# A change to a kernel

A Trainium2 kernel in raw Bass. Each change is traced through the code before it is run; then its result is given, and at the end why.

## The inputs

From the reference program:

~~~python
D_MODEL = 1024
BATCH = 1
SEQ = 512
DEPTH = 2
DEC_BATCH = 8
DEC_SEQ = 1
PAST_LEN = 4096
PAGE_SIZE = 128
N_AB = (DEPTH + 1) // 2
N_C = DEPTH // 2
EPS = 1e-6
D_A = D_MODEL // 2
CONV_W = 31
H_B = 4
D_BV = D_MODEL // 2
D_BK = D_BV // 2
DK_B = D_BK // H_B
DV_B = D_BV // H_B
GATE_RANK = 16
GATE_TAU = 16.0
GLA_CHUNK = 64
D_IN_AB = 2 * D_A + 2 * D_BK + 2 * D_BV + GATE_RANK
H_C = 16
D_NOPE = 64
D_ROPE = 32
D_V = 64
R_Q = 384
R_KV = 256
D_IN_C = R_Q + R_KV + D_ROPE
ROPE_BASE = 10000.0
MLA_SCALE = (D_NOPE + D_ROPE) ** -0.5
Q_BLOCK = 128
H_P = 8
N_KEYS = 128
N_EXPERTS = N_KEYS * N_KEYS
D_KEY = 256
D_HALF = D_KEY // 2
TOPK = 16
PEER_BLOCK = 128
kernel_name = 'hybrid_conv_gla_mla_peer_step'
~~~

The reference program's inputs, by name, type and shape:

~~~text
x_prompt: float32 [1, 512, 1024]
x_sample: float32 [8, 1, 1024]
cache_ckv: float32 [1, 320, 128, 256]
cache_kpe: float32 [1, 320, 128, 32]
state_conv: float32 [1, 8, 30, 512]
state_gla: float32 [1, 8, 4, 64, 128]
page_table: int32 [8, 32]
ab_norm: float32 [1, 1024]
ab_w_in: float32 [1, 1024, 2576]
conv_w: float32 [1, 31, 512]
conv_b: float32 [1, 512]
conv_ln_g: float32 [1, 512]
conv_ln_b: float32 [1, 512]
gla_w_gate: float32 [1, 16, 256]
gla_b_gate: float32 [1, 256]
gla_head_g: float32 [1, 128]
ab_w_out: float32 [1, 1024, 1024]
c_norm: float32 [1, 1024]
c_w_in: float32 [1, 1024, 672]
c_q_norm: float32 [1, 384]
c_kv_norm: float32 [1, 256]
c_w_q_b: float32 [1, 384, 1536]
c_w_uk: float32 [1, 256, 16, 64]
c_w_uv: float32 [1, 256, 16, 64]
c_w_out: float32 [1, 1024, 1024]
ffn_norm: float32 [2, 1024]
peer_w_q: float32 [2, 1024, 2048]
peer_keys: float32 [2, 8, 2, 128, 128]
peer_u: float32 [2, 16384, 1024]
peer_v: float32 [2, 16384, 1024]
final_norm: float32 [1024]
~~~

## The kernel

This version passes the check below. Parts that the changes do not touch are left out, as marked.

~~~python
from contextlib import ExitStack
import itertools
import numpy as np
import concourse.bass as bass
from concourse import mybir
F32 = mybir.dt.float32
I32 = mybir.dt.int32
U32 = mybir.dt.uint32
ALU = mybir.AluOpType
ACT = mybir.ActivationFunctionType
AX = mybir.AxisListType
D_MODEL, SEQ, DEC_BATCH, PAST_LEN, PAGE = 1024, 512, 8, 4096, 128
# ... lines 13 to 16 left out
H_C, D_NOPE, D_ROPE, D_V, R_Q, R_KV = 16, 64, 32, 64, 384, 256
# ... lines 18 to 48 left out
def even_layer(nc, w, out, ident, x_sb):
    with ExitStack() as ctx:
        def sb(name, shape, dt=F32):
            return ctx.enter_context(nc.sbuf_tensor("a_" + name, shape, dt))
# ... lines 53 to 160 left out
        def _(sp):
            sp.dma_start(x_sb[:, 0, :], w["x_prompt"][0, 0:128, :]).then_inc(x_in[0], 16)
            sp.dma_start(ident[:], w["ident"]).then_inc(ident_in, 16)
# ... lines 164 to 228 left out
        def _(act):
# ... lines 230 to 268 left out
            def rows_out(t):
                bank = ps[3 - t % 2]
                act.wait_ge(row_ps, t + 1)
                nc.scalar.copy(v[:, t, :], bank[:, 0:512]).then_inc(row_act, 1)
# ... lines 273 to 280 left out
            def bT_out(t):
                act.wait_ge(bT_ps, t + 1)
                nc.scalar.copy(xT[:, 4:8, cols_of(t)], ps[3][:, 512 * (t % 2):512 * (t % 2) + 512].rearrange("p (c n) -> p c n", c=4)).then_inc(bT_ready, 1)
            act.wait_ge(chan_ps, 1)
            nc.scalar.copy(halves(glow[:]), pair(ps[0])).then_inc(chan_act, 1)
            act.wait_ge(chan_ps, 2)
            nc.scalar.copy(halves(kT[:, 0, 0:TOK]), pair(ps[1])).then_inc(chan_act, 1)
# ... lines 288 to 294 left out
            nc.scalar.copy(halves(kT[:, 1, 0:TOK]), pair(ps[0])).then_inc(chan_act, 1)
# ... lines 296 to 320 left out
            nc.scalar.copy(qk_cols(0, 2), ps[0][:, :].rearrange("p (a n) -> p a n", a=2)).then_inc(kdt_ready, 1)
            nc.scalar.copy(k_rows[:], ps[1][:, 0:DK_B]).then_inc(krow_ready, 1)
# ... lines 323 to 326 left out
            nc.scalar.copy(v_smp[:], ps[3][:, 0:128]).then_inc(smp_v, 1)
# ... lines 328 to 336 left out
            nc.scalar.copy(u_rows[:], ps[2][0:PAD, 0:512]).then_inc(tail_ready, 1)
            nc.scalar.copy(us_rows[:], ps[2][0:DEC_BATCH, 512:1024]).then_inc(tail_ready, 1)
# ... lines 339 to 344 left out
            nc.scalar.copy(xT[:, 4:8, SEQ:PADDED], ps[3][:, 512:640].rearrange("p (c n) -> p c n", c=4)).then_inc(bT_ready, 1)
# ... lines 346 to 356 left out
            for j in range(4):
                nc.scalar.copy(y_smp[:, 256 * j:256 * j + 256], ps[0][32 * j:32 * j + DEC_BATCH, 0:256]).then_inc(ys_ready, 1)
        @block.vector
        def _(dve):
# ... lines 361 to 539 left out
            step(nc.vector.tensor_reduce(conv[:, :, SEQ:TOK], ubuf[:], AX.X, ALU.add))
# ... lines 541 to 563 left out
        def _(pe):
            pe.wait_ge(ident_in, 16)
            def turn_rows(t):
# ... lines 567 to 570 left out
                for k in range(KC):
                    last = nc.tensor.transpose(ps[2 + t % 2][:, 128 * k:128 * k + n], xs[0:n, t % 2, 128 * k:128 * k + 128], ident[0:n, 0:n])
# ... lines 573 to 653 left out
            def turn_keys():
                pe.wait_ge(kD_ready, 1)
                pe.wait_ge(lev_used, 15)
                for c in range(NT):
                    for g in range(2):
                        nc.tensor.transpose(ps[0][:, 256 * c + 128 * g:256 * c + 128 * g + 128], kD[:, g, 128 * c:128 * c + 128], ident[:])
                pe.wait_ge(lev_used, 16)
                for h in range(H_B):
                    rows = slice(64 * (h % 2), 64 * (h % 2) + 64)
                    last = nc.tensor.matmul(ps[1][32 * h:32 * h + 32, 0:DK_B], kT[rows, h // 2, SEQ:PADDED], ident[rows, rows], start=True, stop=True)
# ... lines 664 to 684 left out
            def b_transposed(t):
# ... lines 686 to 691 left out
                for c in range(4):
                    at = 512 * (t % 2) + 128 * c
                    last = nc.tensor.transpose(ps[3][:, at:at + 128], b_rows[:, t % 2, 128 * c:128 * c + 128], ident[:])
                last.then_inc(bT_ps, 1)
            def last_rows():
                pe.wait_ge(u_ready, 4)
                pe.wait_ge(row_act, 2 * NT)
                for c in range(4):
                    nc.tensor.transpose(ps[2][0:PAD, 128 * c:128 * c + 128], u[:, c, SEQ:SEQ + PAD], ident[:])
                    last = nc.tensor.transpose(ps[2][0:DEC_BATCH, 512 + 128 * c:512 + 128 * c + 128], u[:, c, PAD + SEQ:PAD + TOK], ident[:])
# ... lines 702 to 724 left out
            def sample_turned():
                pe.wait_ge(smp_b, 1)
                nc.tensor.transpose(ps[3][:, 512:640], b_smp[:], ident[:]).then_inc(bT_ps, 1)
# ... lines 728 to 840 left out
def peer_layer(nc, w, layer, ident, x_sb, out=None):
    with ExitStack() as ctx:
        def sb(name, shape, dt=F32):
            return ctx.enter_context(nc.sbuf_tensor(f"p{layer}_{name}", shape, dt))
        def psum(name, shape):
            return ctx.enter_context(nc.psum_tensor(f"p{layer}_{name}", shape, F32))
# ... lines 847 to 899 left out
        turn = psum("turn", [128, D_MODEL])
# ... lines 901 to 973 left out
        def _(act):
# ... lines 975 to 983 left out
            def xT_out(t):
                act.wait_ge(xT_ps, t + 1)
                nc.scalar.copy(xT[:], turn[:, :].rearrange("p (k n) -> p k n", k=KC)).then_inc(xT_ready, 1)
# ... lines 987 to 991 left out
            def smp_xT_out():
                act.wait_ge(smp_xT_ps, 1)
                act.wait_ge(zeroed, 2)
                src = turn[:, :].rearrange("p (k n) -> p k n", k=KC)[:, :, 0:DEC_BATCH]
                for u in range(2):
                    for twin in range(2):
                        at = DEC_BATCH * u + 16 * twin
                        nc.scalar.copy(xT_smp[:, u, :, at:at + DEC_BATCH], src).then_inc(smp_xT, 1)
            def smp_spread_out():
                act.wait_ge(smp_spread, 1)
                nc.scalar.copy(x_smp[:], turn[:, :]).then_inc(smp_full, 1)
            def q_out(i):
# ... lines 1004 to 1007 left out
                else:
                    nc.scalar.copy(q_rows[:], q_bank[:, 0:D_KEY]).then_inc(q_ready, 1)
            def qT_out(i, dst):
                act.wait_ge(qT_ps, i + 1)
                nc.scalar.copy(dst, q_bank[:, 256:512].rearrange("p (c n) -> p c n", c=2)).then_inc(qT_ready, 1)
            def s_out(m):
# ... lines 1014 to 1016 left out
                nc.scalar.copy(s[:].rearrange("p c n -> p (c n)"), s_bank[:, 0:256]).then_inc(s_ready, 1)
            def smp_s_out():
                act.wait_ge(smp_s_ps, 1)
                nc.scalar.copy(s_smp[:].rearrange("p c n -> p (c n)"), s_bank[:, 0:256]).then_inc(smp_s, 1)
# ... lines 1021 to 1025 left out
            def weigh(slot, gate, unit=ident, n=128):
# ... lines 1027 to 1117 left out
        def _(dve):
# ... lines 1119 to 1125 left out
            def first_tile():
# ... lines 1127 to 1130 left out
                nc.vector.tensor_tensor(xT[:], turn[:, :].rearrange("p (k n) -> p k n", k=KC), bc(gain_col[:].unsqueeze(2), [128, KC, 128]), ALU.mult).then_inc(xT_ready, 1)
# ... lines 1132 to 1173 left out
            def lookup_first(dst):
# ... lines 1175 to 1186 left out
                nc.vector.tensor_reduce(sel[:, :, at], hit[:, :, at, :], AX.X, ALU.add).then_inc(early, 1)
                dve.wait_ge(early, 5)
                nc.vector.scalar_tensor_tensor(out=dst[:, at], in0=sel[:, 0, at], scalar=float(N_KEYS), in1=sel[:, 1, at], op0=ALU.mult, op1=ALU.add).then_inc(routed_early, 1)
            def lookup_second(dst):
# ... lines 1191 to 1202 left out
                nc.vector.tensor_reduce(sel[:, :, at], hit[:, :, at, :], AX.X, ALU.add).then_inc(looked, 1)
                dve.wait_ge(looked, 4)
                nc.vector.scalar_tensor_tensor(out=dst[:, at], in0=sel[:, 0, at], scalar=float(N_KEYS), in1=sel[:, 1, at], op0=ALU.mult, op1=ALU.add).then_inc(routed, 1)
            def lookup(r, dst):
# ... lines 1207 to 1217 left out
                nc.vector.tensor_reduce(sel[:].rearrange("p c k -> p (c k)"), hit[:].rearrange("p c k j -> p (c k) j"), AX.X, ALU.add).then_inc(looked, 1)
# ... lines 1219 to 1329 left out
        def _(pe):
            def transpose_x(t):
# ... lines 1332 to 1337 left out
                for k in range(KC):
                    last = nc.tensor.transpose(turn[:, 128 * k:128 * k + 128], src[:, 128 * k:128 * k + 128], ident[:])
                last.then_inc(xT_ps, 1)
            def smp_transpose_x():
                pe.wait_ge(smp_x, 1)
                pe.wait_ge(xT_ready, SMP_NORM // H_P + 1)
                for k in range(KC):
                    last = nc.tensor.transpose(turn[:, 128 * k:128 * k + DEC_BATCH], x_smp[0:DEC_BATCH, 128 * k:128 * k + 128], ident[0:DEC_BATCH, 0:DEC_BATCH])
                last.then_inc(smp_xT_ps, 1)
            def smp_spread_x():
                pe.wait_ge(smp_xT, 4)
                for b in range(2):
                    last = nc.tensor.matmul(turn[:, 512 * b:512 * b + 512], spread[:], x_smp[0:DEC_BATCH, 512 * b:512 * b + 512], start=True, stop=True)
# ... lines 1351 to 1367 left out
            def transpose_q(i):
                pe.wait_ge(q_ready, i + 1)
                for c in range(2):
                    last = nc.tensor.transpose(q_bank[:, 256 + 128 * c:256 + 128 * c + 128], q_rows[:, 128 * c:128 * c + 128], ident[:])
# ... lines 1372 to 1443 left out
def latent_projections(nc, w, out, ident, x_sb, smp):
    with ExitStack() as ctx:
        def sb(name, shape, dt=F32):
            return ctx.enter_context(nc.sbuf_tensor("c_" + name, shape, dt))
# ... lines 1448 to 1566 left out
        def _(act):
# ... lines 1568 to 1584 left out
            def latent_out(t):
                act.wait_ge(latT_ps, t + 1)
                lat, rope = ps[1][:, 512:768].rearrange("p (c n) -> p c n", c=2), ps[1][:, 768:896]
                if t == NT:
                    nc.scalar.copy(smp["ckvT"][:], lat[:, :, 0:DEC_BATCH])
                    nc.scalar.copy(smp["kpeT"][:], rope[0:32, 0:DEC_BATCH]).then_inc(rope_copied, 2)
                    return
                nc.scalar.copy(ckvT[:, :, cols_of(t)], lat).then_inc(ckvT_ready, 1)
                by_parity = kT.rearrange("p (a o) n -> p o a n", o=2)
                nc.scalar.copy(by_parity[64:128, 0, :, cols_of(t)], bc(rope[64:128].unsqueeze(1), [64, H_C // 2, 128])).then_inc(rope_copied, 1)
                nc.scalar.copy(by_parity[0:64, 1, :, cols_of(t)], bc(rope[0:64].unsqueeze(1), [64, H_C // 2, 128])).then_inc(rope_copied, 1)
            def v_out(t):
                act.wait_ge(v_ps, t + 1)
                nc.scalar.copy(v[:, t, :], ps[1][:, :]).then_inc(v_ready, 1)
            def k_out(g):
                act.wait_ge(k_ps, g + 1)
                nc.scalar.copy(kT[64:128, 4 * g + 1:4 * g + 4:2, :], k_at(g)[64:128, :].rearrange("p (a n) -> p a n", a=2)).then_inc(k_odd, 1)
# ... lines 1602 to 1607 left out
            def weights_out(i):
# ... lines 1609 to 1612 left out
                nc.scalar.copy(p_blocks(h, t), pT_at[i % 2][:, 0:128 * (t + 1)].rearrange("p (b n) -> p b n", n=128)).then_inc(pT_ready, 1)
# ... lines 1614 to 1639 left out
            nc.scalar.copy(smp["qn2"][:], bc(qs[:, :, 0:64].unsqueeze(2), [128, 4, 2, 64])).then_inc(qn_out, 1)
# ... lines 1641 to 1766 left out
        def _(pe):
            def turn_rows(t):
# ... lines 1769 to 1772 left out
                for k in range(KC):
                    last = nc.tensor.transpose(ps[3][:, 128 * k:128 * k + n], xs[0:n, t % 2, 128 * k:128 * k + 128], ident[0:n, 0:n])
# ... lines 1775 to 1786 left out
            def turn_latents(t):
# ... lines 1788 to 1791 left out
                for c in range(3):
                    nc.tensor.transpose(ps[1][:, 128 * c:128 * c + n], cq[0:n, t % 2, 128 * c:128 * c + 128], ident[0:n, 0:n])
                for c in range(2):
                    nc.tensor.transpose(ps[1][:, 512 + 128 * c:512 + 128 * c + n], ckv[0:n, t % 2, 128 * c:128 * c + 128], ident[0:n, 0:n])
                nc.tensor.transpose(ps[1][:, 768:768 + n], kz[0:n, t % 2].rearrange("p r d -> p (r d)"), ident[0:n, 0:n]).then_inc(latT_ps, 1)
# ... lines 1797 to 1852 left out
            def turn_weights(i):
# ... lines 1854 to 1856 left out
                for b in range(i % NT + 1):
                    last = nc.tensor.transpose(pT_at[i % 2][:, 128 * b:128 * b + 128], sm[:, i % 4, 128 * b:128 * b + 128], ident[:])
# ... lines 1859 to 1898 left out
            sample_queries()
            queries(1)
            scores(0)
            scores(1)
            scores(2)
            for i in range(NU):
                h, t = divmod(i, NT)
                if i + 3 < NU:
                    scores(i + 3)
                turn_weights(i)
                if t == 0 and h + 2 < H_C:
                    queries(h + 2)
                if t == 1 and h and h % 2 == 0:
                    weighted(h // 2 - 1)
            weighted(H_C // 2 - 1)
            pe.wait_ge(wout_in, 16)
            for t in range(NT):
                if t >= 2:
                    pe.wait_ge(y_used, t - 1)
                elif t == 0:
                    pe.wait_ge(max_ready, NU)
                for b in range(2):
                    for k in range(KC):
                        if b == 0 and t == 0 and k == KC - 1:
                            pe.wait_ge(o_used, H_C // 2)
                        last = nc.tensor.matmul(ps[t % 2][:, 512 * b:512 * b + 512], oT[:, k, cols_of(t)], w_out[:, k, 512 * b:512 * b + 512], start=(k == 0), stop=(k == KC - 1))
                last.then_inc(y_ps, 1)
def latent_sample(nc, w, ident, x_sb, smp):
    B, NQ = DEC_BATCH, 4
    BUFS, KEYS_8, PIECES = PAST_BUFS, PAST_PIECE, PAST_PIECES
    G = NP // NQ
    M = 2 * H_C
    KEYS = NQ * 128
    TURNS = G // 2 + 2
    HALF = G // 2
    with ExitStack() as ctx:
        def sb(name, shape, dt=F32):
            return ctx.enter_context(nc.sbuf_tensor("d_" + name, shape, dt))
        sem = signals(nc, ctx, "d_")
        w_up = sb("w_up", [128, 2 * H_C * D_V])
        w_ukT = w_up[:, :].rearrange("p (h r) -> p h r", h=H_C // 2)
        w_uv = w_up[:, :].rearrange("p (c n) -> p c n", c=2)
        four = smp["four"]
        fold = sb("fold", [128, 128])
        fold_h = sb("fold_h", [128, H_C])
        one = sb("one", [1, 1])
        past, past_in = smp["past"][:].rearrange("p (b g r) -> p b g r", b=BUFS, g=PIECES), smp["past_in"]
        def latent(b, slot, c=None):
            at, n = (R_KV * (slot % KEYS_8), R_KV) if c is None else (R_KV * (slot % KEYS_8) + 128 * c, 128)
            return past[:, b % BUFS, slot // KEYS_8, at:at + n]
        W_OUT_IN = (B - 3) % BUFS
        w_out = past[:, W_OUT_IN].rearrange("p s r -> p (s r)")[:, 0:KC * D_MODEL].rearrange("p (k n) -> p k n", k=KC)
        qnT = sb("qnT", [128, H_C // 2, B])
        qlT = sb("qlT", [128, 2, B, M])
        qpT = sb("qpT", [128, B, NQ, M])
        qp_self = sb("qp_self", [32, B, M])
        self_s = sb("self_s", [128, B, B])
        ckvT = sb("ckvT", [128, HALF, 2, KEYS])
        turned_c = sb("turned_c", [128, TURNED_BUFS, KEYS_8, R_KV + D_ROPE])
        kpeT = sb("kpeT", [128, HALF, 128])
        sc = sb("sc", [128, 2 * KEYS])
        self_e = sb("self_e", [128, 128])
        pT = sb("pT", [128, G, 128])
        self_pT = sb("self_pT", [128, M])
        m1 = sb("m1", [128, 2])
        mx = sb("mx", [1, M])
        nmx = sb("nmx", [1, 4, M])
        nbias = sb("nbias", [128, 1])
        sums = sb("sums", [128, 3])
        total = sb("total", [128, 1])
        inv = sb("inv", [128, 1])
        o_n = sb("o_n", [128, R_KV])
        olT = sb("olT", [128, 2, H_C, B])
        oT = sb("oT", [128, KC, B])
        y_row = sc[0:B, :]
        turn = [ctx.enter_context(nc.psum_tensor(f"d_turn{i}", [128, 1024], F32)) for i in range(2)]
        s_bank = ctx.enter_context(nc.psum_tensor("d_s", [128, 2 * KEYS], F32))
        m_bank = ctx.enter_context(nc.psum_tensor("d_m", [128, 512], F32))
        o_bank = ctx.enter_context(nc.psum_tensor("d_o", [128, 2 * R_KV], F32))
        m1_row, bias_col, total_cols = m_bank[0:1, 0:128], m_bank[:, 128:129], m_bank[:, 132:135]
# ... lines 1979 to 1984 stand in the diff
            piece = 2 * b + j // 2
            by_slot = turned_c[:, piece % TURNED_BUFS, :, 0:R_KV].rearrange("p g (c s q) -> p c s g q", c=2, s=KEYS_8)
            return by_slot[:, c, NQ * (j % 2):NQ * (j % 2) + NQ]
        def turned_rope(b, j):
            at = R_KV + 16 * (j % 2)
            return turned_c[:, (2 * b + j // 2) % TURNED_BUFS, :, at:at + 16]
        uk_in, fold_in, uv_in, wout_in, consts = sem("uk_in"), sem("fold_in"), sem("uv_in"), sem("wout_in"), sem("consts")
        qnT_ps, qnT_ready, ql_ps, ql_ready, qp_ps, qp_ready, self_ps, self_ready = (sem(n) for n in (
            "qnT_ps", "qnT_ready", "ql_ps", "ql_ready", "qp_ps", "qp_ready", "self_ps", "self_ready"))
        turn_ps, turn_act, turn_dve, s_ps = sem("turn_ps"), sem("turn_act"), sem("turn_dve"), sem("s_ps")
        max_ready, m1_ready, m1T_ps, mx_ready, nmx_ready, bias_ps, bias_ready, e_ready, self_e_ready = (sem(n) for n in (
            "max_ready", "m1_ready", "m1T_ps", "mx_ready", "nmx_ready", "bias_ps", "bias_ready", "e_ready", "self_e_ready"))
        self_turn_ps, self_pT_ready, total_ps, total_ready, inv_ready, o_ps, o_used, fold_ps, olT_ready = (sem(n) for n in (
            "self_turn_ps", "self_pT_ready", "total_ps", "total_ready", "inv_ready", "o_ps", "o_used", "fold_ps", "olT_ready"))
        oT_ps, oT_ready, y_ps, y_rows, y_used = sem("oT_ps"), sem("oT_ready"), sem("y_ps"), sem("y_rows"), sem("y_used")
        turned_in = [[sem(f"turned_in_{by}{i}") for i in range(TURNED_BUFS)] for by in ("sync", "pool")]
        block = ctx.enter_context(nc.Block())
        KPE, PT, LAST = 0, 5, 0
        GROUP_TURN = (1, 2, 3, 4)
        def turn_count(i, b, half):
            return (2 * HALF + 3) * b - 2 * (b > 0) + (1 + half * (b == B) if i == KPE else 2 * i + half)
        def turned(i, b, half=1):
            if i % 2 == 0:
                return turn_dve, 5 * b + (1 if i == KPE else i + half)
            return turn_act, 6 * b - 2 * (b > 0) + i + half
        def bank(i, half):
            return turn[i % 2][:, KEYS * half:KEYS * half + KEYS]
        def weights_use(b):
            return (PT, b + 1) if b + 1 < B else (LAST, B)
        def weights_turned(b):
            return turned(PT, b + 1) if b + 1 < B else turned(1, B)
        @block.sync
        def _(sp):
            sp.dma_start(w_ukT, w["w_ukT"]).then_inc(uk_in, 16)
            sp.dma_start(fold[:], w["fold"]).then_inc(fold_in, 16)
            sp.dma_start(fold_h[:], w["fold_h"]).then_inc(fold_in, 16)
            def load_turned(piece):
                starts = [nc.sync.value_load(smp["turned_ids"][0:1, at:at + 1], min_val=0, max_val=w["cache_turned"].shape[0] - 128)
                          for at in range(KEYS_8 * piece, KEYS_8 * piece + KEYS_8)]
                if piece >= TURNED_BUFS:
                    sp.wait_ge(s_ps, 2 * ((piece - TURNED_BUFS) // 2 + 1))
                for k, row in enumerate(starts):
                    sp.dma_start(turned_c[:, piece % TURNED_BUFS, k, :], w["cache_turned"][bass.ds(row, 128), :]).then_inc(turned_in[0][piece % TURNED_BUFS], 16)
            load_turned(0)
            load_turned(2)
            sp.wait_ge(ql_ps, 1)
            sp.dma_start(w_uv, w["c_w_uv"][0].rearrange("(k p) h n -> p k (h n)", p=128)).then_inc(uv_in, 16)
            for piece in range(4, 2 * B, 2):
                load_turned(piece)
            sp.wait_ge(o_ps, B - 2)
            sp.dma_start(w_out, w["c_w_out"][0].rearrange("(k p) n -> p k n", p=128)).then_inc(wout_in, 16)
        @block.gpsimd
        def _(pool):
            nc.gpsimd.memset(one[:], 1.0).then_inc(consts, 1)
            nc.gpsimd.memset(self_s[:], NEG_MASK).then_inc(consts, 1)
            nc.gpsimd.memset(self_e[:], 0.0).then_inc(consts, 1)
            def gather_turned(piece):
                if piece >= TURNED_BUFS:
                    pool.wait_ge(s_ps, 2 * ((piece - TURNED_BUFS) // 2 + 1))
                for k in range(KEYS_8):
                    at = KEYS_8 * piece + k
                    nc.gpsimd.indirect_dma_start(out=turned_c[:, piece % TURNED_BUFS, k, :], out_offset=None, in_=w["cache_turned"],
                                                 in_offset=bass.IndirectOffsetOnAxis(ap=smp["turned_ids"][:, at:at + 1], axis=0)
                                                 ).then_inc(turned_in[1][piece % TURNED_BUFS], 16)
            gather_turned(1)
            gather_turned(3)
            for b in range(1, B):
                if 2 * b + 3 < 2 * B:
                    gather_turned(2 * b + 3)
                if b + 2 < B:
                    pool.wait_ge(o_ps, b)
                    gather_past(nc, w, smp, b + 2)
        @block.scalar
        def _(act):
            act.wait_ge(qnT_ps, 1)
            for odd in range(2):
                rows = slice(64 * odd, 64 * odd + 64)
                nc.scalar.copy(qnT[rows].rearrange("p (i j) b -> p i j b", j=2),
                               turn[1][rows, 512:1024].rearrange("p (i j o n) -> p o i j n", i=4, j=2, o=2)[:, odd, :, :, 0:B]).then_inc(qnT_ready, 1)
            def latent_queries_out():
                act.wait_ge(ql_ps, 1)
                for twin in range(2):
                    for odd in range(2):
                        nc.scalar.copy(qlT[:, :, :, H_C * twin:H_C * twin + H_C].rearrange("p c b (a o) -> p o c a b", o=2)[:, odd],
                                       s_bank[:, 512 * odd:512 * odd + 128].rearrange("p (c a b) -> p c a b", c=2, a=8)).then_inc(ql_ready, 1)
                act.wait_ge(consts, 3)
            def page_out(b, g):
                for half in range(2):
                    act.wait_ge(turn_ps, turn_count(GROUP_TURN[g], b, half))
# ... lines 2074 to 2080 stand in the diff
                    act.wait_ge(self_turn_ps, b)
                    act.wait_ge(turn_ps, turn_count(*weights_use(b - 1), 1))
                for half in range(2):
                    at = slice(KEYS * half, KEYS * half + KEYS)
                    nc.scalar.activation(sc[:, at], s_bank[:, at], ACT.Exp, bias=nbias[:], scale=MLA_SCALE, accum_out=sums[:, half:half + 1]).then_inc(e_ready, 1)
                nc.scalar.activation(self_e[:, 0:B], self_s[:, b, :], ACT.Exp, bias=nbias[:], scale=MLA_SCALE, accum_out=sums[:, 2:3]).then_inc(self_e_ready, 1)
            def weights_out(b):
                for half in range(2):
                    act.wait_ge(turn_ps, turn_count(*weights_use(b), half))
                    nc.scalar.copy(pT[:, NQ * half:NQ * half + NQ, :].rearrange("p g n -> p (g n)"), bank(1, half)).then_inc(turn_act, 1)
                act.wait_ge(self_turn_ps, b + 1)
                nc.scalar.copy(self_pT[:], self_turned[:, 0:M]).then_inc(self_pT_ready, 1)
            for b in range(B):
                page_out(b, 0)
                if b == 0:
                    latent_queries_out()
                if b:
                    exps(b - 1)
                page_out(b, 2)
                if b:
                    weights_out(b - 1)
            exps(B - 1)
            weights_out(B - 1)
            act.wait_ge(oT_ps, 1)
            nc.scalar.copy(oT[:].rearrange("p k b -> p (k b)"), m_bank[:, 0:64]).then_inc(oT_ready, 1)
            act.wait_ge(y_ps, 1)
            for j in range(4):
                nc.scalar.copy(y_row[:, 256 * j:256 * j + 256], turn[0][32 * j:32 * j + B, 0:256]).then_inc(y_rows, 1)
        @block.vector
        def _(dve):
            dve.wait_ge(qp_ps, 1)
            src = turn[1][:, 0:512].rearrange("p (h n) -> p n h", h=H_C)[:, 0:B]
            for twin in range(2):
                at = slice(H_C * twin, H_C * twin + H_C)
                nc.vector.tensor_copy(qp_self[:, :, at], src[0:32]).then_inc(qp_ready, 1)
                nc.vector.tensor_tensor(qpT[:, :, :, at], bc(src.unsqueeze(2), [128, B, NQ, H_C]), bc(four[:].unsqueeze(1).unsqueeze(3), [128, B, NQ, H_C]), ALU.mult).then_inc(qp_ready, 1)
            def self_out():
                dve.wait_ge(consts, 3)
                dve.wait_ge(self_ps, 1)
                nc.vector.tensor_copy(self_s[0:M].rearrange("p a b -> p (a b)")[:, 0:B * B:B + 1], m_bank[0:M, 0:B]).then_inc(self_ready, 1)
                dve.wait_ge(self_ready, 1)
            def rope_out(b):
                dve.wait_ge(turn_ps, turn_count(KPE, b, 0))
                nc.vector.tensor_copy(kpeT[:].rearrange("p g n -> p (g n)"), bank(0, 0)).then_inc(turn_dve, 1)
            def page_out(b, g):
                for half in range(2):
                    dve.wait_ge(turn_ps, turn_count(GROUP_TURN[g], b, half))
                    nc.vector.tensor_copy(buf(g)[:, half, :], bank(0, half)).then_inc(turn_dve, 1)
            def partial_max(b):
                dve.wait_ge(s_ps, 2 * (b + 1))
                nc.vector.tensor_reduce(m1[:, 0:1], s_bank[:, :], AX.X, ALU.max).then_inc(max_ready, 1)
                dve.wait_ge(max_ready, b + 1)
                if b:
                    dve.wait_ge(m1T_ps, b)
# ... lines 2135 to 2141 stand in the diff
                nc.vector.tensor_scalar(nmx[:], bc(mx[:].unsqueeze(1), [1, 4, M]), -MLA_SCALE, None, ALU.mult).then_inc(nmx_ready, 1)
            def normed(b):
                dve.wait_ge(total_ps, b + 1)
                nc.vector.tensor_reduce(total[:], total_cols, AX.X, ALU.add).then_inc(total_ready, 1)
                dve.wait_ge(total_ready, b + 1)
                nc.vector.reciprocal(inv[:], total[:]).then_inc(inv_ready, 1)
                dve.wait_ge(inv_ready, b + 1)
                dve.wait_ge(o_ps, b + 1)
                if b:
                    dve.wait_ge(fold_ps, b)
                nc.vector.tensor_scalar(o_n[:], o_bank[:, 0:R_KV], inv[:], None, ALU.mult).then_inc(o_used, 1)
            def folded(b):
                dve.wait_ge(fold_ps, b + 1)
                nc.vector.tensor_copy(olT[:, :, :, b], fold_out.rearrange("p (c h) -> p c h", c=2)).then_inc(olT_ready, 1)
            for b in range(B):
                rope_out(b)
                if b >= 2:
                    folded(b - 2)
                if b:
                    largest(b - 1)
                page_out(b, 1)
                page_out(b, 3)
# ... lines 2164 to 2173 stand in the diff
                dve.wait_ge(y_rows, 2 * n + 2)
                at = slice(512 * n, 512 * n + 512)
                nc.vector.tensor_tensor(x_sb[0:B, NT, at], x_sb[0:B, NT, at], y_row[:, at], ALU.add).then_inc(y_used, 1)
        @block.tensor
        def _(pe):
            for i in range(4):
                last = nc.tensor.transpose(turn[1][:, 512 + 128 * i:512 + 128 * i + 128], smp["qn2"][:, i].rearrange("p o n -> p (o n)"), ident[:])
            last.then_inc(qnT_ps, 1)
            for i in range(4):
                last = nc.tensor.transpose(turn[1][:, 128 * i:128 * i + 128], smp["qp4"][:, i].rearrange("p r d -> p (r d)"), ident[:])
            last.then_inc(qp_ps, 1)
            def latent_queries():
                pe.wait_ge(uk_in, 16)
                for h in range(H_C):
                    rows = slice(64 * (h % 2), 64 * (h % 2) + 64)
                    for c in range(2):
                        at = 512 * (h % 2) + 64 * c + 8 * (h // 2)
                        last = nc.tensor.matmul(s_bank[:, at:at + 8], w_ukT[rows, h // 2, 128 * c:128 * c + 128], qnT[rows, h // 2, :], start=True, stop=True)
                last.then_inc(ql_ps, 1)
            def self_scores():
                pe.wait_ge(ql_ready, 4)
                for b in range(B):
                    dst = m_bank[0:M, b:b + 1]
                    for c in range(2):
                        nc.tensor.matmul(dst, qlT[:, c, b, :], smp["ckvT"][:, c, b:b + 1], start=(c == 0), stop=False)
                    last = nc.tensor.matmul(dst, qp_self[:, b, :], smp["kpeT"][:, b:b + 1], start=False, stop=True)
                last.then_inc(self_ps, 1)
            def turn_free(i, b, half):
                if i == KPE or i == 2 and half == 1:
                    if b:
                        pe.wait_ge(*turned(4, b - 1, half))
                elif i >= 2:
                    pe.wait_ge(*turned(i - 2, b, half))
                elif b:
                    pe.wait_ge(*turned(PT if b > 1 else 3, b - 1, half))
            def turn_rope(b):
                turn_free(KPE, b, 0)
                for g in range(NQ):
                    if g % 2 == 0:
                        pe.wait_ge(past_in[b % BUFS][g // 2], 16 * (b // BUFS + 1))
                    at = KEYS_8 * R_KV + 128 * (g % 2)
                    last = nc.tensor.transpose(turn[0][:, 128 * g:128 * g + 128], past[:, b % BUFS, g // 2, at:at + 128], ident[:])
                last.then_inc(turn_ps, 1)
            def turn_pages(b, g):
                i = GROUP_TURN[g]
                for c in range(2):
                    turn_free(i, b, c)
                    for a in range(NQ):
                        last = nc.tensor.transpose(turn[i % 2][:, KEYS * c + 128 * a:KEYS * c + 128 * a + 128], latent(b, NQ * g + a, c), ident[:])
                    last.then_inc(turn_ps, 1)
            def scores(b, half):
                if half == 0:
                    for g in range(4):
                        pe.wait_ge(*turned(GROUP_TURN[g], b))
                else:
                    for piece in (2 * b, 2 * b + 1):
                        pe.wait_ge(turned_in[piece % 2][piece % TURNED_BUFS], 16 * KEYS_8 * (piece // (2 * TURNED_BUFS) + 1))
                pe.wait_ge(*turned(KPE, b))
                if b:
                    pe.wait_ge(e_ready, 2 * b - 1 + half)
                for c in range(2):
                    for j in range(4):
                        dst = s_bank[group(j), KEYS * half:KEYS * half + KEYS]
                        if half == 0:
                            nc.tensor.matmul(dst, qlT[:, c, b, :], buf(j)[:, c, :], start=(c == 0), stop=False)
                        else:
                            nc.tensor.matmul(dst.rearrange("h (s g q) -> h s g q", s=NQ, g=KEYS_8), qlT[:, c, b, :], turned_slots(b, j, c), start=(c == 0), stop=False)
                for a in range(NQ):
                    for j in range(4):
                        at = KEYS * half + 128 * a
                        dst = s_bank[group(j), at:at + 128]
                        if half == 0:
                            last = nc.tensor.matmul(dst, qpT[:, b, a, :], kpeT[:, j, :], start=False, stop=(a == NQ - 1))
                        else:
                            last = nc.tensor.matmul(dst.rearrange("h (g q) -> h g q", g=KEYS_8), qpT[:, b, a, :], turned_rope(b, j), start=False, stop=(a == NQ - 1))
# ... lines 2249 to 2262 stand in the diff
                    turn_free(*((PT, b + 1) if b + 1 < B else (1, B)), half)
                    for q in range(NQ * half, NQ * half + NQ):
                        last = nc.tensor.transpose(turn[1][:, 128 * q:128 * q + 128], sc[:, 128 * q:128 * q + 128], ident[:])
                    last.then_inc(turn_ps, 1)
                pe.wait_ge(self_e_ready, b + 1)
                if b:
                    pe.wait_ge(self_pT_ready, b)
                nc.tensor.transpose(self_turned, self_e[:], ident[:]).then_inc(self_turn_ps, 1)
            def total_sums(b):
# ... lines 2272 to 2277 stand in the diff
                    pe.wait_ge(past_in[b % BUFS][piece], 16 * (b // BUFS + 1))
                pe.wait_ge(*weights_turned(b))
                pe.wait_ge(self_pT_ready, b + 1)
                if b:
                    pe.wait_ge(o_used, b)
                for q in range(G):
# ... lines 2284 to 2289 stand in the diff
            def fold_heads(b):
                pe.wait_ge(o_used, b + 1)
                if b:
                    pe.wait_ge(olT_ready, b)
                for c in range(2):
                    last = nc.tensor.matmul(fold_out[:, H_C * c:H_C * c + H_C], o_n[:, 128 * c:128 * c + 128], fold_h[:], start=True, stop=True)
                last.then_inc(fold_ps, 1)
            for b in range(B):
                turn_rope(b)
                if b == 0:
                    pe.wait_ge(qnT_ready, 2)
                    pe.wait_ge(qp_ready, 4)
                if b >= 2:
                    fold_heads(b - 2)
                turn_pages(b, 0)
                if b == 0:
                    latent_queries()
                if b == 1:
                    pe.wait_ge(self_ready, 1)
                    pe.wait_ge(consts, 3)
                if b:
                    turn_max(b - 1)
                turn_pages(b, 1)
                if b:
                    spread_max(b - 1)
                turn_pages(b, 2)
                if b == 0:
                    self_scores()
                turn_pages(b, 3)
                scores(b, 0)
                if b:
                    turn_weights(b - 1)
                scores(b, 1)
# ... lines 2323 to 2331 stand in the diff
            fold_heads(B - 1)
            pe.wait_ge(olT_ready, B)
            pe.wait_ge(uv_in, 16)
            for h in range(H_C):
                rows = slice(64 * (h % 2), 64 * (h % 2) + 64)
                for c in range(2):
                    last = nc.tensor.matmul(m_bank[rows, 8 * (h // 2):8 * (h // 2) + 8], w_uv[:, c, 64 * h:64 * h + 64], olT[:, c, h, :], start=(c == 0), stop=(c == 1))
            last.then_inc(oT_ps, 1)
            pe.wait_ge(oT_ready, 1)
            pe.wait_ge(wout_in, 16)
            for k in range(KC):
                for j in range(4):
                    last = nc.tensor.matmul(turn[0][32 * j:32 * j + B, 0:256], oT[:, k, :], w_out[:, k, 256 * j:256 * j + 256], start=(k == 0), stop=(k == KC - 1))
            last.then_inc(y_ps, 1)
PAST_BUFS, PAST_PIECE, PAST_PIECES = 3, 8, NP // 8
TURNED_BUFS = 3
ROW = PAST_PIECE * (R_KV + D_ROPE)
def sample_buffers(nc, ctx):
    def sb(name, shape, dt=F32):
        return ctx.enter_context(nc.sbuf_tensor("smp_" + name, shape, dt))
    sem = signals(nc, ctx, "smp_")
    return {"past": sb("past", [128, PAST_BUFS * PAST_PIECES * ROW]), "past_in": [[sem(f"past_in{b}_{g}") for g in range(PAST_PIECES)] for b in range(PAST_BUFS)],
            "turned_ids": sb("turned_ids", [128, 128], I32), "row_ids": sb("row_ids", [128, DEC_BATCH * PAST_PIECES], I32), "four": sb("four", [128, 4]),
            "ckv": sb("ckv", [128, R_KV]), "ckvT": sb("ckvT", [128, 2, DEC_BATCH]), "kpeT": sb("kpeT", [32, DEC_BATCH]),
            "qn2": sb("qn2", [128, 4, 2, D_NOPE]), "qp4": sb("qp4", [128, 4, 4, D_ROPE])}
def constants():
    p = np.arange(128)
    masks = np.zeros((128, LEVELS + 1, 128), np.int32)
    for l in range(LEVELS):
        hf = 64 >> l
        masks[:, l, :] = ((p[:, None] // (2 * hf) == p[None, :] // (2 * hf))
                          & (p[:, None] // hf % 2 == 0) & (p[None, :] // hf % 2 == 1))
    masks[:, LEVELS, :] = np.eye(128)
    pos = np.full((128, NT + 1), PAST_LEN, np.float32)
    pos[:, 0:NT] = 128 * np.arange(NT)[None, :] + p[:, None]
    inv = np.power(np.float32(ROPE_BASE), -np.arange(D_ROPE // 2, dtype=np.float32) / np.float32(D_ROPE // 2)).astype(np.float32)
    ang = (pos[:, :, None] * inv).astype(np.float32)
    cos, sin = np.cos(ang).astype(np.float32), np.sin(ang).astype(np.float32)
    c = np.ascontiguousarray(np.concatenate([cos, cos], axis=2)[:, 0:NT].transpose(2, 1, 0)).reshape(D_ROPE, SEQ)
    s = np.ascontiguousarray(np.concatenate([-sin, sin], axis=2)[:, 0:NT].transpose(2, 1, 0)).reshape(D_ROPE, SEQ)
    one = np.ones((D_ROPE, SEQ), np.float32)
    return {"cos2": np.concatenate([cos, cos], axis=2), "sin2": np.concatenate([-sin, sin], axis=2),
            "causal": np.concatenate([np.zeros((128, SEQ - 128)), np.where(p[None, :] <= p[:, None], 0.0, NEG_MASK)], axis=1).astype(np.float32),
            "turn_q": np.stack([np.concatenate([one, one, c, s]), np.concatenate([c, s, one, one])], axis=1),
            "four": (p[:, None] // D_ROPE == np.arange(4)[None, :]).astype(np.float32),
            "ident": np.eye(128, dtype=np.float32),
            "fold": (p[:, None] % 32 == p[None, :] % 32).astype(np.float32),
            "fold_h": (p[:, None] % 32 == np.arange(H_C)[None, :]).astype(np.float32), "level_masks": masks,
            "own_row32": (p[:, None] % 32 == np.arange(DEC_BATCH)[None, :]).astype(np.float32),
            "own_col32": np.tile(np.eye(DEC_BATCH, 32, dtype=np.float32)[None], (128, 1, 1)),
            "iota16": np.tile(np.arange(TOPK, dtype=np.float32), (128, 1)),
            "spread": (p[None, :] // TOPK == np.arange(DEC_BATCH)[:, None]).astype(np.float32),
            "spread8": (p[None, :] % DEC_BATCH == np.arange(DEC_BATCH)[:, None]).astype(np.float32),
            "own_row": (p[:, None] % DEC_BATCH == np.arange(DEC_BATCH)[None, :]).astype(np.float32),
            "low_half": np.stack([p % 32 < 16, p % 32 >= 16], axis=1).astype(np.float32),
            "lane": p.astype(np.float32)[:, None],
            "sixteenth": (p % TOPK).astype(np.float32)[:, None]}
def laid_out(a):
    def cols(v):
        return np.ascontiguousarray(v.reshape(-1, 128).T)
    def query_columns():
        q = a["c_w_q_b"][0].reshape(R_Q, H_C // 2, 2, D_NOPE + D_ROPE)
        nope, pe = q[..., :D_NOPE], q[..., D_NOPE:]
        turned = np.concatenate([pe[..., 16:], pe[..., :16]], axis=-1)
        even, odd = np.concatenate([nope, pe, turned], axis=-1)[:, :, 0], np.concatenate([pe, turned, nope], axis=-1)[:, :, 1]
        return np.ascontiguousarray(np.stack([even, odd], axis=2)).reshape(R_Q, H_C * 128)
    def turned_cache():
        ckv = a["cache_ckv"][0].reshape(-1, 16, 8, 2, 128).transpose(0, 4, 3, 2, 1).reshape(-1, 128, R_KV)
        kpe = a["cache_kpe"][0].reshape(-1, 16, 2, 4, D_ROPE).transpose(0, 3, 4, 2, 1).reshape(-1, 128, D_ROPE)
        return np.ascontiguousarray(np.concatenate([ckv, kpe], axis=2)).reshape(-1, R_KV + D_ROPE)
    def low_rows(g):
        rows = np.zeros((4, 32, D_BK), g.dtype)
        rows[:, 32 - GATE_RANK:] = g
        return rows.reshape(128, D_BK)
    return {
        "gate_rows": lambda: low_rows(a["gla_w_gate"][0]),
        "w_qx": query_columns,
        "ab_norm_cols": lambda: cols(a["ab_norm"][0]),
        "conv_w_cols": lambda: np.ascontiguousarray(a["conv_w"][0].reshape(CONV_W, 4, 128).transpose(2, 1, 0)),
        "chan_cols": lambda: np.ascontiguousarray(np.stack([cols(a[n][0]) for n in ("conv_b", "conv_ln_g", "conv_ln_b")], axis=1)),
# ... lines 2412 to 2426 left out
def program(nc, w, out):
    with ExitStack() as ctx:
        ident = ctx.enter_context(nc.sbuf_tensor("ident", [128, 128], F32))
        x_sb = ctx.enter_context(nc.sbuf_tensor("x_sb", [128, NT + 1, D_MODEL], F32))
        even_layer(nc, w, out, ident, x_sb)
        peer_layer(nc, w, 0, ident, x_sb)
        with ExitStack() as odd:
            smp = sample_buffers(nc, odd)
            latent_projections(nc, w, out, ident, x_sb, smp)
            latent_sample(nc, w, ident, x_sb, smp)
        peer_layer(nc, w, 1, ident, x_sb, out)
# ... lines 2438 to 2448 left out
    arrays.update((k, a) for k, a in constants().items() if k in _USED)
    arrays.update((k, f()) for k, f in laid_out({n: np.asarray(a) for n, a in inputs.items()}).items() if k in _USED)
# ... lines 2451 to 2456 left out
~~~

## The check

Each version is built for the chip and then run in the instruction-level simulator with its race detector on. The run must end, and the outputs must be finite and agree with the reference within bounds. A version can fail by a data race, a semaphore race, a deadlock, NaN or inf, wrong values, a read of memory that it has not written, or a refusal by the build. The simulator fills memory that was never written with NaN and refuses most reads of bytes that still belong to an earlier tile.

## Change 1, to the kernel above

~~~diff
--- before.py
+++ after.py
@@ -1979,6 +1979,10 @@
         fold_out, self_turned = m_bank[:, 192:192 + 2 * H_C], m_bank[:, 256:384]
         def group(j):
             return slice(M * j, M * j + M)
+        def max_row(b):
+            return m1_row if b < B - 1 else turn[0][0:1, 0:128]
+        def max_bias(b):
+            return bias_col if b < B - 1 else turn[0][:, 128:129]
         def buf(g):
             return ckvT[:, g]
         def turned_slots(b, j, c):
@@ -2074,7 +2078,7 @@
                     nc.scalar.copy(buf(g)[:, half, :], bank(1, half)).then_inc(turn_act, 1)
             def exps(b):
                 act.wait_ge(bias_ps, b + 1)
-                nc.scalar.copy(nbias[:], bias_col).then_inc(bias_ready, 1)
+                nc.scalar.copy(nbias[:], max_bias(b)).then_inc(bias_ready, 1)
                 act.wait_ge(bias_ready, b + 1)
                 if b:
                     act.wait_ge(total_ps, b)
@@ -2135,7 +2139,7 @@
                 nc.vector.tensor_tensor(m1[:, 1:2], m1[:, 0:1], self_s[:, b, b:b + 1], ALU.max).then_inc(m1_ready, 1)
             def largest(b):
                 dve.wait_ge(m1T_ps, b + 1)
-                nc.vector.tensor_reduce(mx[:], m1_row.rearrange("p (j h) -> p h j", j=4), AX.X, ALU.max).then_inc(mx_ready, 1)
+                nc.vector.tensor_reduce(mx[:], max_row(b).rearrange("p (j h) -> p h j", j=4), AX.X, ALU.max).then_inc(mx_ready, 1)
                 dve.wait_ge(mx_ready, b + 1)
                 if b:
                     dve.wait_ge(bias_ps, b)
@@ -2164,10 +2168,11 @@
                 if b == 0:
                     self_out()
                 partial_max(b)
+                if b == B - 1:
+                    largest(b)
                 if b:
                     normed(b - 1)
             folded(B - 2)
-            largest(B - 1)
             normed(B - 1)
             folded(B - 1)
             for n in range(2):
@@ -2249,14 +2254,14 @@
                 last.then_inc(s_ps, 1)
             def turn_max(b):
                 pe.wait_ge(m1_ready, b + 1)
-                if b:
+                if 0 < b < B - 1:
                     pe.wait_ge(olT_ready, b)
-                nc.tensor.transpose(m1_row, m1[:, 1:2], ident[:]).then_inc(m1T_ps, 1)
+                nc.tensor.transpose(max_row(b), m1[:, 1:2], ident[:]).then_inc(m1T_ps, 1)
             def spread_max(b):
                 pe.wait_ge(nmx_ready, b + 1)
                 if b:
                     pe.wait_ge(bias_ready, b)
-                nc.tensor.matmul(bias_col, nmx[:].rearrange("p j h -> p (j h)"), one[:], start=True, stop=True).then_inc(bias_ps, 1)
+                nc.tensor.matmul(max_bias(b), nmx[:].rearrange("p j h -> p (j h)"), one[:], start=True, stop=True).then_inc(bias_ps, 1)
             def turn_weights(b):
                 for half in range(2):
                     pe.wait_ge(e_ready, 2 * b + 1 + half)
@@ -2272,6 +2277,8 @@
                 pe.wait_ge(self_pT_ready, b + 1)
                 if b == 0:
                     pe.wait_ge(fold_in, 32)
+                if b == B - 1:
+                    pe.wait_ge(olT_ready, b)
                 nc.tensor.matmul(total_cols, fold[:], sums[:], start=True, stop=True).then_inc(total_ps, 1)
             def weighted(b):
                 for piece in range(2, PIECES):
@@ -2284,6 +2291,8 @@
                     for j in range(4):
                         slot = NQ * (4 * (q // 4) + j) + q % 4
                         nc.tensor.matmul(o_bank[group(j), 0:R_KV], pT[:, q, group(j)], latent(b, slot), start=(q == 0), stop=(q == G - 1 and j > 0))
+                    if b == B - 2 and q == HALF - 1:
+                        turn_max(B - 1)
                 nc.tensor.matmul(o_bank[group(0), 0:R_KV], self_pT[:], smp_rows(b), start=False, stop=True).then_inc(o_ps, 1)
             def smp_rows(b):
                 return smp["ckv"][:]
@@ -2323,9 +2332,8 @@
                 if b:
                     total_sums(b - 1)
                     weighted(b - 1)
+            spread_max(B - 1)
             fold_heads(B - 2)
-            turn_max(B - 1)
-            spread_max(B - 1)
             turn_weights(B - 1)
             total_sums(B - 1)
             weighted(B - 1)
~~~

### Trace

1. Hunks in order.
 - `max_row`, `max_bias`: for b = B-1 = 7 the row and the bias column move from `m_bank` to `turn[0]`, columns 0:128 and 128:129.
 - `exps` copies `nbias` from `max_bias(b)`.
 - `largest` reduces `max_row(b)`.
 - DVE loop: `largest(7)` runs after `partial_max(7)` and before `normed(6)`; it was after `folded(6)`.
 - `turn_max`: the `olT_ready` wait is dropped for b = 7; `spread_max` writes `max_bias(b)`.
 - `total_sums(7)` gains `pe.wait_ge(olT_ready, b)`.
 - `weighted(6)` issues `turn_max(7)` after q = HALF-1.
 - PE tail: `spread_max(7)` now precedes `fold_heads(6)`.

2. Sizes. PAST_LEN/PAGE gives 32 slots, which with NQ = 4 gives G = 8 and HALF = 4, so `turn_max(7)` follows q = 3 of `weighted(6)`. `turn[0]` is 1024 fp32, two banks; the new columns lie in its first. `m_bank` is 512 fp32, exactly one 2 KiB bank: total 132:135, `fold_out` 192:224, `self_turned` 256:384.

3. PE order from b = 7: `scores(7,0)`, `turn_weights(6)`, `scores(7,1)`, `total_sums(6)`, `weighted(6)` with `turn_max(7)` inside, `spread_max(7)`, `fold_heads(6)`, `turn_weights(7)`, `total_sums(7)`, `weighted(7)`. DVE: `page_out(7,3)`, `partial_max(7)`, `largest(7)`, `normed(6)`, `folded(6)`, `normed(7)`, `folded(7)`. ACT: `exps(6)`, `page_out(7,2)`, `weights_out(6)`, `exps(7)`, `weights_out(7)`.

4. Does the inner `turn_max(7)` deadlock? It waits `m1_ready` 8. `partial_max(7)` needs `s_ps` 16, given by `scores(7,1)` earlier on PE, and `m1T_ps` 7, given by `turn_max(6)`. `largest(7)` needs `m1T_ps` 8, then `bias_ps` 7 from `spread_max(6)`. `weighted(6)` itself needs `o_used` 6, from `normed(5)` one DVE iteration earlier. `normed(6)` comes after `largest(7)`, and needs `total_ps` 7 and `o_ps` 7; neither waits on `normed(6)`. No cycle up to here.

5. Tail waits. `spread_max(7)` needs `nmx_ready` 8 and `bias_ready` 7, from `largest(7)` and `exps(6)`. `fold_heads(6)` needs `o_used` 7 and `olT_ready` 6. `total_sums(7)` needs `olT_ready` 7 from `folded(6)`, which needs `fold_ps` 7 from `fold_heads(6)`, already issued. Every wait has an earlier source, so the program ends.

6. Is `turn[0]` free at `turn_max(7)`? Its last earlier user is `turn_pages(7,3)`, copied out by DVE `page_out(7,3)`. `scores(7,0)` waits `turned(4, 7)`, which is `turn_dve` 5*7+5 = 40, covering both halves. `turn_weights` writes `turn[1]` only. Free.

7. Inside that bank: `largest(7)` reads the row, and `spread_max(7)` writes column 128 only after `nmx_ready` 8, which follows the read. ACT reads the column after `bias_ps` 8. The later `turn[0]` write is the output projection, behind `oT_ready`, after ACT's whole chain. Operands are PE writes to PSUM and DVE/ACT reads of one PSUM input; legal. The `start=True` matmul clears bits, not data, and no group is open there; the open group of `weighted(6)` is in `o_bank`.

8. `m1`, `nmx`, `nbias` reuse: `m1` is overwritten after `m1T_ps` 7, `nmx` after `bias_ps` 7. `exps(7)` rewrites `sums` after `total_ps` 7, and `sc` after `turn_count(5,7,1)` = 75+10+1 = 86, the last half of `turn_weights(6)`. Values remain as intended.

9. Now the removed wait. Formerly `turn_max(7)`, right after `fold_heads(6)`, waited `olT_ready` 7, so everything PE later put in `m_bank` came after `folded(6)` had read `fold_out`. What is the first PE write to `m_bank` after `fold_heads(6)` now? `spread_max(7)` and `turn_max(7)` go to `turn[0]`. `turn_weights(7)` comes next and ends in `nc.tensor.transpose(self_turned, self_e[:], ident[:])`, writing `m_bank[:, 256:384]`. The new `olT_ready` wait stands later, in `total_sums(7)`.

10. Does anything else order `folded(6)` before that transpose? The waits of `turn_weights(7)`: `e_ready` 15 and 16, `turn_free(1, 8, half)` giving `turned(PT, 7, half)` on `turn_act`, `self_e_ready` 8, `self_pT_ready` 7. All are ACT increments. `exps(7)` on ACT waits `bias_ps` 8, `total_ps` 7, `self_turn_ps` 7 and `turn_ps` 86, all PE increments issued before `fold_heads(6)`. `bias_ps` 8 leads back to DVE only through `nmx_ready` 8, which precedes `normed(6)` and `folded(6)`. `fold_heads(6)` waits `o_used` 7, which also precedes `folded(6)`. No path includes `olT_ready` 7.

11. So DVE's `nc.vector.tensor_copy(olT[:, :, :, b], fold_out...)` with b = 6 and PE's transpose touch the same bank, all four quadrants, unordered. Columns 192:224 and 256:384 are disjoint, but the Trainium skill's PSUM page states that a TensorE write and a VectorE read of one bank and quadrant at once raise a collision even at disjoint columns, and asks for guarding by bank, not address.

12. Earlier trips for comparison: at b = 7, `turn_max(6)` waits `olT_ready` 6 before `turn_weights(6)` writes `self_turned`, so the pair is ordered there. Only the last trip loses it.

13. Is overlap plausible in time? `exps(7)` must finish two 512-element exponentials and a short one before `self_e_ready` 8, while DVE needs `normed(6)`'s three operations, a small fold and a copy. DVE probably finishes first, so a detector looking only at coinciding times could miss it. One that follows ordering would not.

14. Other `m_bank` pairs: `normed(6)` reads the totals before `o_used` 7, which `fold_heads(6)` awaits; `total_sums(7)` waits `self_pT_ready` 8 and `olT_ready` 7. ACT's read of `self_turned` in `weights_out(7)` is likewise unordered with `folded(6)`, a second face of the same gap.

15. Weighing: no deadlock, no stale value and no illegal operand was found. The one fault is the unguarded `m_bank` access in `turn_weights(7)` against `folded(6)`, because the replacement wait stands one block too late. The forecast is a PSUM bank race, with the remaining doubt being that typical timing separates the two accesses.

Verdict before the run: it fails with a data race (chance of passing: 27 in 100).

### Result

The version failed with a data race.

~~~text
PsumBankConflict: PSUM bank conflict (core 0): PE WRITE(d_m) and the earlier DVE READ(d_m) both use PSUM bank 6, partitions 0-31, and nothing orders them: the earlier instruction is DVE instruction #2665 and engine PE is only synchronized with DVE instructions through #2664.
Prior Instruction I-16604 : DVE TensorCopy wait:S[d_fold_ps]>=7 out=[dt.float32@d_olT_set+6:[[256, 128], [8, 32]]] in=[dt.float32@d_m_set+192:[[512, 128], [1, 32]]]  update:S[d_olT_ready]++1
Current Instruction I-17995 :  PE Matmult wait:S[d_self_pT_ready]>=7 out=[dt.float32@d_m_set+256:[[512, 128], [1, 128]]] in=[dt.float32@ident_set:[[128, 128], [1, 128]], dt.float32@d_self_e_set:[[128, 128], [1, 128]]] start_tensor_calc=True stop_tensor_calc=True is_transpose=True tile_size=(128, 128) tile_position=(0, 0)  update:S[d_self_turn_ps]++1
~~~

## Trying a fix

Steps 9 to 11 found it: the PE write to `d_m` +256 is the `self_turned` transpose of `turn_weights(7)`, waiting `self_pT_ready` 7; the DVE read at +192 is `folded(6)`. The `olT_ready` 7 wait must move ahead of that transpose, which also covers step 14's ACT read.

~~~diff
--- before.py
+++ after.py
@@ -2271,4 +2271,6 @@
                     last.then_inc(turn_ps, 1)
                 pe.wait_ge(self_e_ready, b + 1)
+                if b == B - 1:
+                    pe.wait_ge(olT_ready, b)
                 if b:
                     pe.wait_ge(self_pT_ready, b)
@@ -2278,6 +2280,4 @@
                 if b == 0:
                     pe.wait_ge(fold_in, 32)
-                if b == B - 1:
-                    pe.wait_ge(olT_ready, b)
                 nc.tensor.matmul(total_cols, fold[:], sums[:], start=True, stop=True).then_inc(total_ps, 1)
             def weighted(b):
~~~

The transpose now follows `folded(6)`, and ACT's read follows through `self_turn_ps` 8. `fold_heads(6)` is issued before the wait and gives `fold_ps` 7, so `folded(6)` can supply count 7 without a cycle. `total_sums(7)` comes later on PE and stays covered. The remaining risk is a second fault in the new `turn[0]` use that the first hid; the recount of its readers and writers found none. Chance of passing: 93 in 100.

The patched version passed the check.

The run confirms that the moved wait satisfies the checker; the patched version was not run on a chip. The patch cures the fault and keeps the move to `turn[0]`. It gives up only the freedom of the `self_e` transpose to run before `folded(6)` is done. Dropping the wait from `total_sums(7)` was not tested alone, though that block stands later on PE.

## Why change 1 failed

The deciding rule is in the Trainium skill's PSUM page: order two engines by bank and quadrant, not by address.

In the kernel before the change, `turn_max(7)` with `if b: pe.wait_ge(olT_ready, b)` ran ahead of `turn_weights(7)` and protected the pair.

On a chip, overlap raises `PSUM_COLLISION` and spoils the read even at disjoint columns; whether the two coincide in time is not run.

The trace in hindsight. The forecast was right, and by the true cause. Steps 9 to 11 decided it and hold: the first `m_bank` write after `fold_heads(6)`, then the search for any path carrying `olT_ready` 7. Two steps are worded too widely. Step 6's "`turn_weights` writes `turn[1]` only" holds between the two `turn` tensors, since it also writes `self_turned` in `m_bank`, as step 9 says. Step 8's "`m1` is overwritten after `m1T_ps` 7" holds for `m1[:, 1:2]`, the column that PE reads; `m1[:, 0:1]` is rewritten before that wait. Recounted: `turn_dve` 5*7+5 = 40; `turn_count(5, 7, 1)` = 77-2+1+10 = 86; `e_ready` 15 and 16.

Step 13 guessed at timing, which the result does not measure; the message shows only that the checker follows ordering. Step 2 takes 32 slots from PAST_LEN/PAGE, as the line defining `NP` is left out.

To carry over. When an access moves to another PSUM bank and takes its wait along or loses it, find the next instruction on that engine that still touches the old bank in a quadrant that the other engine's guarded access uses, at any column, and check that the replacement wait, or some other path of waits, orders it after that access. Check also the instructions on a third engine that had their order through that wait.
